# A change to a kernel

A Trainium2 kernel in Tile for eight cores. Each change is traced through the code before it is run; then its result is given, and at the end why.

## The inputs

From the reference program:

~~~python
D_MODEL = 1024
BATCH = 1
SEQ = 512
DEPTH = 1
DIFF_HEADS = 4
DIFF_QK_DIM = 64
DIFF_V_DIM = 2 * DIFF_QK_DIM
DIFF_WIDTH = DIFF_HEADS * DIFF_V_DIM
MOBA_HEADS = 8
MOBA_HEAD_DIM = 64
MOBA_WIDTH = MOBA_HEADS * MOBA_HEAD_DIM
MOBA_BLOCK = 256
MOBA_TOPK = 3
MOBA_Q_CHUNK = 16
MIX_WIDTH = DIFF_WIDTH + MOBA_WIDTH
IN_WIDTH = 4 * DIFF_WIDTH + 4 * MOBA_WIDTH
N_BUCKETS = 32
MAX_DISTANCE = 128
N_BIAS_HEADS = DIFF_HEADS + MOBA_HEADS
Q_BLOCK = 128
NORM_EPS = 1e-6
SUBLN_EPS = 1e-5
NEG = -1e30
kernel_name = "hymba_diff_moba_hybrid"
_drawn_inputs = setup_float32
def setup_float32(seed: int = 0) -> dict:
    key = jax.random.key(0)
    ks = jax.random.split(key, 8)
    x = jax.random.normal(ks[0], (BATCH, SEQ, D_MODEL), jnp.float32)
    norm_pre_g = 1.0 + 0.02 * jax.random.normal(ks[1], (DEPTH, D_MODEL), jnp.float32)
    w_in = jax.random.normal(ks[2], (DEPTH, D_MODEL, IN_WIDTH), jnp.float32) * D_MODEL ** -0.5
    diff_lambda = 0.1 * jax.random.normal(ks[3], (DEPTH, 4, DIFF_QK_DIM), jnp.float32)
    diff_subln_g = 1.0 + 0.02 * jax.random.normal(ks[4], (DEPTH, DIFF_V_DIM), jnp.float32)
    w_out = jax.random.normal(ks[5], (DEPTH, MIX_WIDTH, D_MODEL), jnp.float32) * MIX_WIDTH ** -0.5
    norm_post_g = 1.0 + 0.02 * jax.random.normal(ks[6], (DEPTH, D_MODEL), jnp.float32)
    rel_bias = 0.2 * jax.random.normal(ks[7], (N_BUCKETS, N_BIAS_HEADS), jnp.float32)
    return {"x": x, "norm_pre_g": norm_pre_g, "w_in": w_in, "diff_lambda": diff_lambda,
            "diff_subln_g": diff_subln_g, "w_out": w_out, "norm_post_g": norm_post_g,
            "rel_bias": rel_bias}
def setup_float32(seed=0):
    import zlib
    import numpy as np
    out = dict(_drawn_inputs(seed))
    spreads = {}
    factors = {'diff_lambda': 8.0, 'diff_subln_g': 4.119, 'norm_post_g': 3.88}
    for name, (base, spread) in spreads.items():
        noise = np.random.default_rng([zlib.crc32(name.encode()), seed]).standard_normal(out[name].shape)
        drawn = base * np.exp(spread * noise) if base else spread * noise
        out[name] = __import__('jax').numpy.asarray(drawn.astype(out[name].dtype))
    for name, factor in factors.items():
        out[name] = (out[name] * factor).astype(out[name].dtype)
    return out
def setup_inputs():
    return {k: jnp.asarray(v).astype(jnp.bfloat16) for k, v in setup_float32(0).items()}
~~~

## The kernel

This version passes the check below.

~~~python
import math
import numpy as np
from concourse import bass, mybir
F32 = mybir.dt.float32
BF16 = mybir.dt.bfloat16
ALU = mybir.AluOpType
ACT = mybir.ActivationFunctionType
GROUPS = [list(range(8))]
NEG = -1.0e30
N_BUCKETS, MAX_DISTANCE = 32, 128
def input_shard_spec():
    return {"w_in": (None, None, "core_a")}
def _bucket(n):
    n = np.maximum(n, 0)
    exact = N_BUCKETS // 2
    nf = np.maximum(n, 1).astype(np.float32)
    large = exact + (
        np.log(nf / np.float32(exact), dtype=np.float32)
        / np.float32(math.log(MAX_DISTANCE / exact))
        * np.float32(N_BUCKETS - exact)
    ).astype(np.int32)
    return np.where(n < exact, n, np.minimum(large, N_BUCKETS - 1))
def _bias_table():
    dist = np.arange(255, -128, -1)
    t = np.zeros((33, 383), np.float32)
    ok = dist >= 0
    t[_bucket(dist)[ok], np.nonzero(ok)[0]] += 1.0
    t[31, ok] -= 1.0
    t[32, ~ok] = 1.0
    return t
def _role_table():
    t = np.zeros((8, 27), np.float32)
    for r in range(8):
        diff = r < 4
        t[r, :3] = [-0.5, 1.0, 0.0] if diff else [0.0, 0.0, 1.0]
        for c in range(2):
            t[r, 3 + 12 * c + (r if diff else 2 * r - 4 + c)] = 1.0
    return t
def kernel(tc, ins, outs):
    with (
        tc.sbuf_pool(name="const", bufs=1) as cp,
        tc.sbuf_pool(name="work", bufs=2) as wp,
        tc.psum_pool(name="psA", bufs=5) as psA,
        tc.psum_pool(name="psP", bufs=2) as psP,
        tc.psum_pool(name="psO", bufs=1) as psO,
        tc.manual_schedule(),
    ):
        hT = [cp.tile([128, 2, 4, 8, 32], BF16, name=f"hT{c}") for c in range(2)]
        oT = [cp.tile([128, 8, 32], BF16, name=f"oT{c}") for c in range(2)]
        gat = [cp.tile([128, 8, 256], BF16, name=f"gat{c}") for c in range(2)]
        with tc.collective(
            replica_groups=GROUPS, shared_outs=[t[:] for t in hT + oT + gat], sems=8
        ) as cc:
            _body(tc, ins, outs[0], cp, wp, psA, psP, psO, cc, hT, oT, gat)
def _body(tc, ins, out, cp, wp, psA, psP, psO, cc, hT, oT, gat):
    nc = tc.nc
    x, w_in, w_out = ins["x"], ins["w_in"], ins["w_out"]
    bias_tab = nc.inline_tensor(_bias_table(), name="bias_tab")
    role_tab = nc.inline_tensor(_role_table(), name="role_tab")
    LAM0 = 0.8 - 0.6 * math.exp(0.0)
    AX = mybir.AxisListType.X
    def const(value, name, dtype=F32, shape=(128, 1)):
        t = cp.tile(list(shape), dtype, name=name)
        nc.vector.memset(t[:], value)
        return t
    xt = cp.tile([128, 2, 256], BF16, name="xt")
    w = cp.tile([128, 8, 4, 128], BF16, name="w")
    wo = cp.tile([128, 8, 1024], BF16, name="wo")
    w_view = w_in[0].rearrange("(n p h) (i c) -> p n (h i) c", n=4, h=2, i=4)
    def load_w(eng, col, n):
        eng.dma_start(
            out=w[:, 2 * n : 2 * n + 2].rearrange("p h i c -> p (h i) c"),
            in_=w_view[:, n, :, bass.ds(col, 128)],
        )
    nc.scalar.preload_act_table_set("natural_log_exp_and_others")
    pid_s = nc.sync.partition_id()
    pid_a = nc.scalar.partition_id()
    x_view = x[0].rearrange("(c r) (n f) -> n r c f", c=2, n=4)
    row0 = nc.sync.snap(pid_s * 32)
    nc.sync.dma_start(out=xt[:, 0, :], in_=x_view[:, bass.ds(row0, 32), 0, :])
    row_a = nc.scalar.snap(pid_a * 32)
    nc.scalar.dma_start(out=xt[:, 1, :], in_=x_view[:, bass.ds(row_a, 32), 1, :])
    col_a = nc.scalar.snap((pid_a % 4) * 128)
    load_w(nc.scalar, col_a, 0)
    g_pre = cp.tile([128, 8], BF16, name="g_pre")
    nc.sync.dma_start(
        out=g_pre[:].rearrange("p (n h) -> p n h", h=2),
        in_=ins["norm_pre_g"][0].rearrange("(n p h) -> p n h", n=4, h=2),
        allow_slow_non_contiguous=True,
    )
    col_s = nc.sync.snap((pid_s % 4) * 128)
    load_w(nc.sync, col_s, 1)
    role = cp.tile([128, 27], F32, name="role")
    nc.sync.dma_start(out=role[:], in_=role_tab[bass.ds(pid_s, 1), :].broadcast_to([128, 27]))
    relb = cp.tile([32, 12], BF16, name="relb")
    nc.sync.dma_start(out=relb[:], in_=ins["rel_bias"][:, :])
    btab = cp.tile([33, 383], F32, name="btab")
    nc.sync.dma_start(out=btab[:], in_=bias_tab[:])
    load_w(nc.sync, col_s, 2)
    ones = const(1.0, "ones", BF16, (128, 128))
    one = const(1.0, "one")
    ident = cp.tile([128, 128], BF16, name="ident")
    nc.gpsimd.affine_select(
        out=ident[:], in_=ones[:], pattern=[[-1, 128]], compare_op=ALU.is_equal,
        fill=0.0, base=0, channel_multiplier=1,
    )
    junkw = const(0.0, "junkw", BF16, (128, 512))
    eps6 = const(1e-6, "eps6")
    eps5 = const(1e-5, "eps5")
    mean = const(1.0 / 128.0, "mean", BF16, (128, 128))
    relb16 = cp.tile([33, 2], BF16, name="relb16")
    nc.vector.memset(relb16[32:33, :], NEG)
    qz = [cp.tile([128, 2, 256], BF16, name=f"qz{c}") for c in range(2)]
    for c in range(2):
        nc.vector.memset(qz[c][64:128, 0, :], 0.0)
        nc.vector.memset(qz[c][0:64, 1, :], 0.0)
    id32 = cp.tile([128, 32], F32, name="id32")
    nc.vector.tensor_reduce(
        out=id32[:], in_=ident[:].rearrange("p (n a) -> p a n", n=4), axis=AX, op=ALU.add
    )
    comb = cp.tile([128, 4, 32], BF16, name="comb")
    nc.vector.tensor_scalar(
        out=comb[:], in0=id32[:].unsqueeze(1).broadcast_to([128, 4, 32]),
        scalar1=1.0 / 1024.0, scalar2=None, op0=ALU.mult,
    )
    comb2 = comb[:].rearrange("p n a -> p (n a)")
    def heat(k, n=512):
        for _ in range(k):
            hw = psO.tile([128, 512], F32, name="o")
            nc.tensor.matmul(hw[:, 0:n], lhsT=ones[:], rhs=junkw[:, 0:n], start=True, stop=True)
    def power(name, ss, eps, expo):
        t = wp.tile(list(ss.shape), F32, name=name + "_t")
        nc.scalar.activation(t[:], ss, ACT.Ln, bias=eps[:])
        r = wp.tile(list(ss.shape), F32, name=name + "_r")
        nc.scalar.activation(r[:], t[:], ACT.Exp, scale=expo)
        return r
    heat(5)
    ssx = wp.tile([128, 2], BF16, name="ssx")
    junk = wp.tile([128, 2, 256], F32, name="xj")
    with nc.allow_low_precision(reason="partial sums of squares feed a bf16 matmul"):
        nc.scalar.activation(junk[:, 0, :], xt[:, 0, :], ACT.Square, accum_out=ssx[:, 0:1])
        nc.vector.tensor_tensor_reduce(
            out=junk[:, 1, :], in0=xt[:, 1, :], in1=xt[:, 1, :], scale=1.0, scalar=0.0,
            op0=ALU.mult, op1=ALU.add, accum_out=ssx[:, 1:2],
        )
    sx = psA.tile([128, 2], F32, name="bank")
    nc.tensor.matmul(sx[:], lhsT=comb2, rhs=ssx[:], start=True, stop=True)
    heat(1, 256)
    rx = power("rx", sx[:], eps6, -0.5)
    hs = [cp.tile([128, 2, 4, 32], BF16, name=f"hs{c}") for c in range(2)]
    tps = []
    for c in range(2):
        dx = wp.tile([128, 128], BF16, name="dx")
        nc.vector.tensor_scalar(
            out=dx[:], in0=ident[:], scalar1=rx[:, c : c + 1], scalar2=None, op0=ALU.mult
        )
        tp = psP.tile([128, 2, 128], F32, name="pt")
        tps.append(tp)
        for hh in range(2):
            nc.tensor.matmul(
                tp[:, hh, :], lhsT=xt[:, c, hh::2], rhs=dx[:],
                start=(hh == 0), stop=True, skip_group_check=True,
            )
    def share(c):
        nc.vector.tensor_tensor(
            out=hs[c][:], in0=tps[c][:].rearrange("p h (n a) -> p h n a", n=4),
            in1=g_pre[:].rearrange("p (n h) -> p h n", h=2).unsqueeze(3).broadcast_to([128, 2, 4, 32]),
            op=ALU.mult,
        )
        dst = hT[c][:].rearrange("p h n r a -> p (h n) r a")
        inc = cc.remote_dma_broadcast_einops(
            dst, hs[c][:].rearrange("p h n a -> p (h n) a"),
            remote_sem=cc.sems[c], repeat="R p f a -> S p f R a",
        )
        cc.wait_inc(cc.sems[c], inc, acquire=[dst])
    share(0)
    nc.vector.tensor_copy(w[0:1, 6:8, 0, 0:1], hs[0][0:1, :, 0, 0:1])
    load_w(nc.sync, col_s, 3)
    pick = wp.tile([32, 2, 12], F32, name="pick")
    nc.vector.tensor_tensor(
        out=pick[:], in0=relb[:].unsqueeze(1).broadcast_to([32, 2, 12]),
        in1=role[0:32, 3:27].rearrange("p (c h) -> p c h", c=2), op=ALU.mult,
    )
    with nc.allow_low_precision(reason="one of the twelve terms is nonzero"):
        nc.vector.tensor_reduce(out=relb16[0:32, :], in_=pick[:], axis=AX, op=ALU.add)
    share(1)
    btab16 = cp.tile([33, 383], BF16, name="btab16")
    nc.scalar.copy(btab16[:], btab[:])
    heat(4)
    vp = psA.tile([2, 383], F32, name="bank")
    nc.tensor.matmul(vp[:], lhsT=relb16[:], rhs=btab16[:], start=True, stop=True)
    vec = cp.tile([2, 383], BF16, name="vec")
    nc.scalar.copy(vec[:], vp[:])
    bS = cp.tile([128, 2, 256], BF16, name="bS")
    for c in range(2):
        src = vec[c : c + 1, 127:128]
        nc.scalar.dma_start(
            out=bS[:, c, :], in_=bass.AP(src.tensor, src.offset, [src.ap[0], [-1, 128], [1, 256]])
        )
    heat(2, 256)
    lamp = cp.tile([128, 4, 64], BF16, name="lamp")
    nc.sync.dma_start(out=lamp[:], in_=ins["diff_lambda"][0:1].broadcast_to([128, 4, 64]))
    subg = cp.tile([128, 1], BF16, name="subg")
    nc.sync.dma_start(
        out=subg[:], in_=ins["diff_subln_g"][0:1, :].rearrange("o p -> p o"),
        allow_slow_non_contiguous=True,
    )
    gpost = cp.tile([128, 256], BF16, name="gpost")
    for n in range(4):
        nc.sync.dma_start(
            out=gpost[32 * n : 32 * n + 32, :],
            in_=ins["norm_post_g"][0:1, 256 * n : 256 * n + 256].broadcast_to([32, 256]),
        )
    expo, flag, nflag = (role[:, k : k + 1] for k in range(3))
    lprod = cp.tile([128, 2, 64], F32, name="lprod")
    nc.gpsimd.tensor_tensor(out=lprod[:], in0=lamp[:, 0::2, :], in1=lamp[:, 1::2, :], op=ALU.mult)
    lsum = cp.tile([128, 2], F32, name="lsum")
    nc.vector.tensor_reduce(out=lsum[:], in_=lprod[:], axis=AX, op=ALU.add)
    lexp = cp.tile([128, 2], F32, name="lexp")
    nc.scalar.activation(lexp[:], lsum[:], ACT.Exp)
    ml = cp.tile([128, 1], F32, name="ml")
    nc.gpsimd.tensor_tensor(out=ml[:], in0=lexp[:, 1:2], in1=lexp[:, 0:1], op=ALU.subtract)
    nc.gpsimd.tensor_scalar(
        out=ml[:], in0=ml[:], scalar1=-LAM0, scalar2=flag, op0=ALU.add, op1=ALU.mult
    )
    nc.gpsimd.tensor_tensor(out=ml[:], in0=ml[:], in1=nflag, op=ALU.add)
    gscale = cp.tile([128, 1], F32, name="gscale")
    nc.gpsimd.tensor_scalar(
        out=gscale[:], in0=subg[:], scalar1=1.0 - LAM0, scalar2=flag, op0=ALU.mult, op1=ALU.mult
    )
    nc.gpsimd.tensor_tensor(out=gscale[:], in0=gscale[:], in1=nflag, op=ALU.add)
    nc.vector.tensor_copy(wo[0:1, :, 0:1], hT[0][0:1, 0, 0, :, 0:1])
    for t in range(8):
        nc.sync.dma_start(out=wo[:, t], in_=w_out[0, 128 * t : 128 * t + 128, :])
    kT = [cp.tile([128, 256], BF16, name=f"kT{c}") for c in range(2)]
    v1 = [cp.tile([128, 2, 2, 128], BF16, name=f"v1{c}") for c in range(2)]
    gate = [cp.tile([128, 256], F32, name=f"gate{c}") for c in range(2)]
    ogT = [cp.tile([128, 256], BF16, name=f"ogT{c}") for c in range(2)]
    fin = [cp.tile([128, 256], BF16, name=f"fin{c}") for c in range(2)]
    st = {}
    def hrow(c, k):
        return hT[c][:, k % 2, k // 2].rearrange("p r a -> p (r a)")
    def proj_qk(c, ks=range(8)):
        if 0 in ks:
            st["qk", c] = psA.tile([128, 2, 256], F32, name="bank")
        qk = st["qk", c]
        for k in ks:
            for sec in (1, 0):
                nc.tensor.matmul(
                    qk[:, sec, :], lhsT=w[:, k, sec, :], rhs=hrow(c, k),
                    start=(k == 0 and sec == 1), stop=(k == 7), skip_group_check=True,
                )
    def keep_qk(c):
        qk = st.pop(("qk", c))
        nc.scalar.copy(kT[c][:], qk[:, 1, :])
        nc.scalar.activation(qz[c][0:64, 0, :], qk[0:64, 0, :], ACT.Copy, scale=0.125)
        nc.vector.tensor_scalar(
            out=qz[c][64:128, 1, :], in0=qk[64:128, 0, :], scalar1=0.125, scalar2=None, op0=ALU.mult
        )
    def proj_v(c, ks=range(8)):
        if 0 in ks:
            st["vg", c] = psA.tile([128, 2, 256], F32, name="bank")
        vg = st["vg", c]
        for k in ks:
            for b in range(2):
                nc.tensor.matmul(
                    vg[:, 0, 128 * b : 128 * b + 128],
                    lhsT=hrow(c, k)[:, 128 * b : 128 * b + 128], rhs=w[:, k, 2, :],
                    start=(k == 0 and b == 0), stop=(k == 7), skip_group_check=True,
                )
    def keep_v(c):
        v = st["vg", c][:, 0, :].rearrange("p (b h e) -> p b h e", b=2, h=2)
        nc.scalar.activation(v1[c][:, :, 0, 0:64], v[:, :, 0, :], ACT.Copy)
        nc.scalar.activation(v1[c][:, :, 0, 64:128], v[:, :, 1, :], ACT.Copy, scale=flag)
        nc.vector.tensor_scalar(
            out=v1[c][:, :, 1, 0:64], in0=v[:, :, 0, :], scalar1=flag, scalar2=None, op0=ALU.mult
        )
        nc.vector.tensor_copy(v1[c][:, :, 1, 64:128], v[:, :, 1, :])
    def proj_g(c, ks=range(8)):
        vg = st["vg", c]
        for k in ks:
            nc.tensor.matmul(
                vg[:, 1, :], lhsT=w[:, k, 3, :], rhs=hrow(c, k),
                start=False, stop=(k == 7), skip_group_check=True,
            )
    def keep_g(c):
        z = st.pop(("vg", c))[:, 1, :]
        e = wp.tile([128, 256], F32, name="ge")
        nc.scalar.activation(e[:], z, ACT.Exp, scale=-1.0)
        l = wp.tile([128, 256], F32, name="gl")
        nc.scalar.activation(l[:], e[:], ACT.Ln, bias=one[:])
        sg = wp.tile([128, 256], F32, name="gs")
        nc.scalar.activation(sg[:], l[:], ACT.Exp, scale=-1.0)
        st["zg", c] = (z, sg)
    def gates(c):
        z, sg = st.pop(("zg", c))
        nc.vector.scalar_tensor_tensor(
            out=gate[c][:], in0=z, scalar=gscale[:, 0:1], in1=sg[:], op0=ALU.mult, op1=ALU.mult
        )
    def scores(i):
        n = 128 * (i + 1)
        ch, b0 = i // 2, 128 * (i % 2)
        if i < 2:
            bank = psA.tile([128, 2, n], F32, name="bank")
            s = [bank[:, c, :] for c in range(2)]
        else:
            bank = None
            s = [psA.tile([128, 512], F32, name="bank")[:, 0:n] for c in range(2)]
        st["s", i] = (bank, s)
        for c in range(2):
            for kc in range(ch + 1):
                m = min(256, n - 256 * kc)
                nc.tensor.matmul(
                    s[c][:, 256 * kc : 256 * kc + m], lhsT=qz[ch][:, c, b0 : b0 + 128],
                    rhs=kT[kc][:, 0:m], start=(kc == 0 and (c == 0 or i > 1)), stop=False,
                    skip_group_check=True,
                )
            m = min(256, n)
            nc.tensor.matmul(
                s[c][:, n - m : n], lhsT=ident[:], rhs=bS[:, c, 256 - m : 256], start=False, stop=True,
                skip_group_check=True,
            )
    def soft(i):
        n = 128 * (i + 1)
        bank, s = st.pop(("s", i))
        nm = wp.tile([128, 2], F32, name="nm")
        sums = wp.tile([128, 2], F32, name="sums")
        p = wp.tile([128, 2, 512], BF16, name="p")
        st["p", i] = (p, sums)
        if bank is not None:
            nc.vector.tensor_reduce(out=nm[:], in_=bank[:], axis=AX, op=ALU.max, negate=True)
        for c in range(2):
            if bank is None:
                nc.vector.tensor_reduce(
                    out=nm[:, c : c + 1], in_=s[c], axis=AX, op=ALU.max, negate=True
                )
            nc.scalar.activation(
                p[:, c, 0:n], s[c], ACT.Exp, bias=nm[:, c : c + 1], accum_out=sums[:, c : c + 1]
            )
    def norm(i):
        p, sums = st.pop(("p", i))
        rec = wp.tile([128, 2], F32, name="rec")
        dg = wp.tile([128, 2, 128], BF16, name="dg")
        st["pd", i] = (p, dg)
        for c in range(2):
            nc.vector.reciprocal(rec[:, c : c + 1], sums[:, c : c + 1])
            nc.vector.tensor_scalar(
                out=dg[:, c, :], in0=ident[:], scalar1=rec[:, c : c + 1],
                scalar2=ml[:, 0:1] if c else 1.0, op0=ALU.mult, op1=ALU.mult,
            )
    def turn(i, engines):
        p, dg = st.pop(("pd", i))
        pts = wp.tile([128, 4, 2, 128], BF16, name="pts")
        st["pts", i] = pts
        for j0, eng in zip(range(0, i + 1, 2), engines):
            j1 = min(j0 + 2, i + 1)
            pt = psP.tile([128, 2, 2, 128], F32, name="pt")
            for c in range(2):
                for j in range(j0, j1):
                    nc.tensor.matmul(
                        pt[:, j - j0, c, :], lhsT=p[:, c, 128 * j : 128 * j + 128], rhs=dg[:, c, :],
                        start=(j == j0 and c == 0), stop=True, skip_group_check=True,
                    )
            if eng == "D":
                nc.vector.tensor_copy(pts[:, j0:j1], pt[:, 0 : j1 - j0])
            else:
                nc.scalar.copy(pts[:, j0:j1], pt[:, 0 : j1 - j0])
    def mix(i):
        ch, b0 = i // 2, 128 * (i % 2)
        pts = st.pop(("pts", i))
        if i % 2 == 0:
            st["o", ch] = psO.tile([128, 512], F32, name="o")
        a = st["o", ch][:, b0 : b0 + 128]
        for j in range(i + 1):
            for c in range(2):
                nc.tensor.matmul(
                    a, lhsT=v1[j // 2][:, j % 2, c, :], rhs=pts[:, j, c, :],
                    start=(j == 0 and c == 0), stop=(j == i and c == 1), skip_group_check=True,
                )
    def rms(ch, b0, m):
        o = st["o", ch]
        a, ms = o[:, b0 : b0 + m], o[:, 256 + b0 : 256 + b0 + m]
        sq = wp.tile([128, m], BF16, name="sq")
        nc.scalar.activation(sq[:], a, ACT.Square)
        nc.tensor.matmul(ms, lhsT=mean[:], rhs=sq[:], start=True, stop=True, skip_group_check=True)
        x1 = wp.tile([128, m], F32, name="x1")
        nc.vector.tensor_tensor(out=x1[:], in0=a, in1=gate[ch][:, b0 : b0 + m], op=ALU.mult)
        rs = power("rs", ms, eps5, expo)
        st["r", ch, b0] = (x1, rs, m)
    def gated(ch, b0):
        x1, rs, m = st.pop(("r", ch, b0))
        nc.vector.tensor_tensor(out=ogT[ch][:, b0 : b0 + m], in0=x1[:], in1=rs[:], op=ALU.mult)
    def swap(ph):
        inc = cc.remote_dma_broadcast_einops(
            oT[ph][:], ogT[ph][:], remote_sem=cc.sems[2 + ph], rearrange="R p (S a) -> S p R a",
        )
        cc.wait_inc(cc.sems[2 + ph], inc, acquire=[oT[ph][:]])
    def project_out(ph):
        y = psA.tile([128, 512], F32, name="bank")
        st["y", ph] = y
        for r in range(8):
            for n in range(4):
                nc.tensor.matmul(
                    y[32 * n : 32 * n + 32, 0:256], lhsT=oT[ph][:, r, :],
                    rhs=wo[:, r, 256 * n : 256 * n + 256], start=(r == 0), stop=(r == 7),
                    tile_position=(0, 32 * n),
                )
    def close(ph):
        y = st.pop(("y", ph))
        ysq = wp.tile([128, 256], BF16, name="yj")
        ssy = wp.tile([128, 1], BF16, name="ssy")
        with nc.allow_low_precision(reason="partial sums of squares feed a bf16 matmul"):
            nc.scalar.activation(ysq[:], y[:, 0:256], ACT.Square, accum_out=ssy[:])
        yg = wp.tile([128, 256], F32, name="yg")
        nc.vector.tensor_tensor(out=yg[:], in0=y[:, 0:256], in1=gpost[:], op=ALU.mult)
        nc.tensor.matmul(y[:, 256:257], lhsT=comb2, rhs=ssy[:], start=True, stop=True)
        ry = power("ry", y[:, 256:257], eps6, -0.5)
        o_view = out[0].rearrange("(h r a) c -> h a r c", h=2, r=8)
        nc.vector.scalar_tensor_tensor(
            out=fin[ph][:], in0=yg[:], scalar=ry[:, 0:1], in1=xt[:, ph, :], op0=ALU.mult, op1=ALU.add
        )
        for half in range(2):
            part = slice(64 * half, 64 * half + 64)
            sem = cc.sems[4 + 2 * ph + half]
            inc = cc.remote_dma_broadcast_einops(
                gat[ph][part], fin[ph][part], remote_sem=sem, repeat="R p f -> S p R f"
            )
            cc.wait_inc(sem, inc, acquire=[gat[ph][part]])
            for n in (2 * half, 2 * half + 1):
                nc.sync.dma_start(
                    out=o_view[ph, :, :, 256 * n : 256 * n + 256], in_=gat[ph][32 * n : 32 * n + 32]
                )
    early, late = range(6), range(6, 8)
    proj_qk(0, early)
    proj_v(0, early)
    proj_g(0, early)
    proj_qk(0, late)
    keep_qk(0)
    proj_v(0, late)
    proj_g(0, late)
    keep_v(0)
    scores(0)
    soft(0)
    scores(1)
    soft(1)
    proj_qk(1)
    norm(0)
    norm(1)
    keep_qk(1)
    turn(0, "D")
    turn(1, "A")
    proj_v(1)
    scores(2)
    keep_v(1)
    keep_g(0)
    soft(2)
    scores(3)
    mix(0)
    mix(1)
    gates(0)
    rms(0, 0, 256)
    soft(3)
    gated(0, 0)
    swap(0)
    norm(2)
    proj_g(1)
    turn(2, "DA")
    norm(3)
    keep_g(1)
    mix(2)
    project_out(0)
    gates(1)
    turn(3, "DA")
    rms(1, 0, 128)
    mix(3)
    close(0)
    gated(1, 0)
    rms(1, 128, 128)
    gated(1, 128)
    swap(1)
    project_out(1)
    close(1)
~~~

## The check

Each version is built for the chip and then run in the instruction-level simulator with its race detector on. The run must end, and the outputs must be finite and agree with the reference within bounds. A version can fail by a data race, a semaphore race, a deadlock, NaN or inf, wrong values, a read of memory that it has not written, or a refusal by the build. The simulator fills memory that was never written with NaN and refuses most reads of bytes that still belong to an earlier tile. Tile gives a tile its slot at its first write; tiles of one tag take their slots in the order in which the code first writes them, while other ready work may be reordered; a deadlock over slots is found when the kernel is built. The race detector takes semaphore waits and drains, with what follows from them, as order. Queue order serves between TensorE's matmuls and transposes, except in the row-tile case below; on another engine it does not order a compute instruction's write after an earlier compute instruction's read, whatever the distance. It also counts as data races, when nothing orders them, two engines on one PSUM bank and 32-partition quadrant, reads included; two matmuls from different row tiles of one tiling mode into one bank and quadrant; and two Pool instructions in which different Q7 cores both read or both write the same 16 partitions, the cores being counted from each operand's start partition. A wait on an engine's compute instruction covers its earlier compute instructions. Most reads of SBUF or PSUM bytes last written under another tensor's name are refused, padding included.

## Change 1, to the kernel above

~~~diff
--- before.py
+++ after.py
@@ -64,39 +64,33 @@
         nc.vector.memset(t[:], value)
         return t
     xt = cp.tile([128, 2, 256], BF16, name="xt")
-    w = cp.tile([128, 8, 4, 128], BF16, name="w")
+    w = cp.tile([128, 4, 8, 128], BF16, name="w")
     wo = cp.tile([128, 8, 1024], BF16, name="wo")
-    w_view = w_in[0].rearrange("(n p h) (i c) -> p n (h i) c", n=4, h=2, i=4)
-    def load_w(eng, col, n):
-        eng.dma_start(
-            out=w[:, 2 * n : 2 * n + 2].rearrange("p h i c -> p (h i) c"),
-            in_=w_view[:, n, :, bass.ds(col, 128)],
-        )
+    w_view = w_in[0].rearrange("(t p) (i c) -> p t i c", p=128, i=4)
+    def load_w(eng, col, sec):
+        eng.dma_start(out=w[:, sec], in_=w_view[:, :, sec, bass.ds(col, 128)])
     nc.scalar.preload_act_table_set("natural_log_exp_and_others")
     pid_s = nc.sync.partition_id()
     pid_a = nc.scalar.partition_id()
     x_view = x[0].rearrange("(c r) (n f) -> n r c f", c=2, n=4)
     row0 = nc.sync.snap(pid_s * 32)
-    nc.sync.dma_start(out=xt[:, 0, :], in_=x_view[:, bass.ds(row0, 32), 0, :])
-    row_a = nc.scalar.snap(pid_a * 32)
-    nc.scalar.dma_start(out=xt[:, 1, :], in_=x_view[:, bass.ds(row_a, 32), 1, :])
+    for c in range(2):
+        nc.sync.dma_start(out=xt[:, c, :], in_=x_view[:, bass.ds(row0, 32), c, :])
     col_a = nc.scalar.snap((pid_a % 4) * 128)
-    load_w(nc.scalar, col_a, 0)
+    load_w(nc.scalar, col_a, 1)
     g_pre = cp.tile([128, 8], BF16, name="g_pre")
     nc.sync.dma_start(
-        out=g_pre[:].rearrange("p (n h) -> p n h", h=2),
-        in_=ins["norm_pre_g"][0].rearrange("(n p h) -> p n h", n=4, h=2),
+        out=g_pre[:], in_=ins["norm_pre_g"][0].rearrange("(t p) -> p t", p=128),
         allow_slow_non_contiguous=True,
     )
+    load_w(nc.scalar, col_a, 0)
     col_s = nc.sync.snap((pid_s % 4) * 128)
-    load_w(nc.sync, col_s, 1)
     role = cp.tile([128, 27], F32, name="role")
     nc.sync.dma_start(out=role[:], in_=role_tab[bass.ds(pid_s, 1), :].broadcast_to([128, 27]))
     relb = cp.tile([32, 12], BF16, name="relb")
     nc.sync.dma_start(out=relb[:], in_=ins["rel_bias"][:, :])
     btab = cp.tile([33, 383], F32, name="btab")
     nc.sync.dma_start(out=btab[:], in_=bias_tab[:])
-    load_w(nc.sync, col_s, 2)
     ones = const(1.0, "ones", BF16, (128, 128))
     one = const(1.0, "one")
     ident = cp.tile([128, 128], BF16, name="ident")
@@ -124,9 +118,9 @@
         scalar1=1.0 / 1024.0, scalar2=None, op0=ALU.mult,
     )
     comb2 = comb[:].rearrange("p n a -> p (n a)")
+    hw = psO.tile([128, 512], F32, name="o")
     def heat(k, n=512):
         for _ in range(k):
-            hw = psO.tile([128, 512], F32, name="o")
             nc.tensor.matmul(hw[:, 0:n], lhsT=ones[:], rhs=junkw[:, 0:n], start=True, stop=True)
     def power(name, ss, eps, expo):
         t = wp.tile(list(ss.shape), F32, name=name + "_t")
@@ -134,36 +128,33 @@
         r = wp.tile(list(ss.shape), F32, name=name + "_r")
         nc.scalar.activation(r[:], t[:], ACT.Exp, scale=expo)
         return r
-    heat(5)
-    ssx = wp.tile([128, 2], BF16, name="ssx")
-    junk = wp.tile([128, 2, 256], F32, name="xj")
+    hs = [cp.tile([128, 2, 4, 32], BF16, name=f"hs{c}") for c in range(2)]
+    heat(6)
+    ssx = [wp.tile([128, 1], BF16, name=f"ssx{c}") for c in range(2)]
     with nc.allow_low_precision(reason="partial sums of squares feed a bf16 matmul"):
-        nc.scalar.activation(junk[:, 0, :], xt[:, 0, :], ACT.Square, accum_out=ssx[:, 0:1])
+        xj = wp.tile([128, 256], F32, name="xj")
+        nc.scalar.activation(xj[:], xt[:, 0, :], ACT.Square, accum_out=ssx[0][:])
+        xj = wp.tile([128, 256], F32, name="xj")
         nc.vector.tensor_tensor_reduce(
-            out=junk[:, 1, :], in0=xt[:, 1, :], in1=xt[:, 1, :], scale=1.0, scalar=0.0,
-            op0=ALU.mult, op1=ALU.add, accum_out=ssx[:, 1:2],
-        )
-    sx = psA.tile([128, 2], F32, name="bank")
-    nc.tensor.matmul(sx[:], lhsT=comb2, rhs=ssx[:], start=True, stop=True)
-    heat(1, 256)
-    rx = power("rx", sx[:], eps6, -0.5)
-    hs = [cp.tile([128, 2, 4, 32], BF16, name=f"hs{c}") for c in range(2)]
-    tps = []
+            out=xj[:], in0=xt[:, 1, :], in1=xt[:, 1, :], scale=1.0, scalar=0.0,
+            op0=ALU.mult, op1=ALU.add, accum_out=ssx[1][:],
+        )
     for c in range(2):
+        sx = psP.tile([128, 512], F32, name="pt")
+        nc.tensor.matmul(sx[:, 256:257], lhsT=comb2, rhs=ssx[c][:], start=True, stop=True)
+        heat(1, 256)
+        rx = power("rx", sx[:, 256:257], eps6, -0.5)
         dx = wp.tile([128, 128], BF16, name="dx")
         nc.vector.tensor_scalar(
-            out=dx[:], in0=ident[:], scalar1=rx[:, c : c + 1], scalar2=None, op0=ALU.mult
-        )
-        tp = psP.tile([128, 2, 128], F32, name="pt")
-        tps.append(tp)
+            out=dx[:], in0=ident[:], scalar1=rx[:, 0:1], scalar2=None, op0=ALU.mult
+        )
         for hh in range(2):
             nc.tensor.matmul(
-                tp[:, hh, :], lhsT=xt[:, c, hh::2], rhs=dx[:],
-                start=(hh == 0), stop=True, skip_group_check=True,
-            )
-    def share(c):
+                sx[:, 128 * hh : 128 * hh + 128], lhsT=xt[:, c, 128 * hh : 128 * hh + 128],
+                rhs=dx[:], start=(hh == 0), stop=True, skip_group_check=True,
+            )
         nc.vector.tensor_tensor(
-            out=hs[c][:], in0=tps[c][:].rearrange("p h (n a) -> p h n a", n=4),
+            out=hs[c][:], in0=sx[:, 0:256].rearrange("p (h n a) -> p h n a", h=2, n=4),
             in1=g_pre[:].rearrange("p (n h) -> p h n", h=2).unsqueeze(3).broadcast_to([128, 2, 4, 32]),
             op=ALU.mult,
         )
@@ -173,8 +164,8 @@
             remote_sem=cc.sems[c], repeat="R p f a -> S p f R a",
         )
         cc.wait_inc(cc.sems[c], inc, acquire=[dst])
-    share(0)
-    nc.vector.tensor_copy(w[0:1, 6:8, 0, 0:1], hs[0][0:1, :, 0, 0:1])
+    nc.vector.tensor_copy(w[0:1, 2:4, 0, 0:1], hs[1][0:1, :, 0, 0:1])
+    load_w(nc.sync, col_s, 2)
     load_w(nc.sync, col_s, 3)
     pick = wp.tile([32, 2, 12], F32, name="pick")
     nc.vector.tensor_tensor(
@@ -183,10 +174,9 @@
     )
     with nc.allow_low_precision(reason="one of the twelve terms is nonzero"):
         nc.vector.tensor_reduce(out=relb16[0:32, :], in_=pick[:], axis=AX, op=ALU.add)
-    share(1)
     btab16 = cp.tile([33, 383], BF16, name="btab16")
     nc.scalar.copy(btab16[:], btab[:])
-    heat(4)
+    heat(2)
     vp = psA.tile([2, 383], F32, name="bank")
     nc.tensor.matmul(vp[:], lhsT=relb16[:], rhs=btab16[:], start=True, stop=True)
     vec = cp.tile([2, 383], BF16, name="vec")
@@ -197,7 +187,7 @@
         nc.scalar.dma_start(
             out=bS[:, c, :], in_=bass.AP(src.tensor, src.offset, [src.ap[0], [-1, 128], [1, 256]])
         )
-    heat(2, 256)
+    heat(2)
     lamp = cp.tile([128, 4, 64], BF16, name="lamp")
     nc.sync.dma_start(out=lamp[:], in_=ins["diff_lambda"][0:1].broadcast_to([128, 4, 64]))
     subg = cp.tile([128, 1], BF16, name="subg")
@@ -240,19 +230,22 @@
     st = {}
     def hrow(c, k):
         return hT[c][:, k % 2, k // 2].rearrange("p r a -> p (r a)")
-    def proj_qk(c, ks=range(8)):
-        if 0 in ks:
-            st["qk", c] = psA.tile([128, 2, 256], F32, name="bank")
-        qk = st["qk", c]
-        for k in ks:
-            for sec in (1, 0):
-                nc.tensor.matmul(
-                    qk[:, sec, :], lhsT=w[:, k, sec, :], rhs=hrow(c, k),
-                    start=(k == 0 and sec == 1), stop=(k == 7), skip_group_check=True,
-                )
-    def keep_qk(c):
+    def proj_k(c):
+        qk = psA.tile([128, 2, 256], F32, name="bank")
+        st["qk", c] = qk
+        for k in range(8):
+            nc.tensor.matmul(
+                qk[:, 1, :], lhsT=w[:, 1, k, :], rhs=hrow(c, k), start=(k == 0), stop=(k == 7),
+                skip_group_check=True,
+            )
+        nc.scalar.copy(kT[c][:], qk[:, 1, :])
+    def proj_q(c):
         qk = st.pop(("qk", c))
-        nc.scalar.copy(kT[c][:], qk[:, 1, :])
+        for k in range(8):
+            nc.tensor.matmul(
+                qk[:, 0, :], lhsT=w[:, 0, k, :], rhs=hrow(c, k), start=False, stop=(k == 7),
+                skip_group_check=True,
+            )
         nc.scalar.activation(qz[c][0:64, 0, :], qk[0:64, 0, :], ACT.Copy, scale=0.125)
         nc.vector.tensor_scalar(
             out=qz[c][64:128, 1, :], in0=qk[64:128, 0, :], scalar1=0.125, scalar2=None, op0=ALU.mult
@@ -265,7 +258,7 @@
             for b in range(2):
                 nc.tensor.matmul(
                     vg[:, 0, 128 * b : 128 * b + 128],
-                    lhsT=hrow(c, k)[:, 128 * b : 128 * b + 128], rhs=w[:, k, 2, :],
+                    lhsT=hrow(c, k)[:, 128 * b : 128 * b + 128], rhs=w[:, 2, k, :],
                     start=(k == 0 and b == 0), stop=(k == 7), skip_group_check=True,
                 )
     def keep_v(c):
@@ -280,7 +273,7 @@
         vg = st["vg", c]
         for k in ks:
             nc.tensor.matmul(
-                vg[:, 1, :], lhsT=w[:, k, 3, :], rhs=hrow(c, k),
+                vg[:, 1, :], lhsT=w[:, 3, k, :], rhs=hrow(c, k),
                 start=False, stop=(k == 7), skip_group_check=True,
             )
     def keep_g(c):
@@ -430,53 +423,49 @@
                 nc.sync.dma_start(
                     out=o_view[ph, :, :, 256 * n : 256 * n + 256], in_=gat[ph][32 * n : 32 * n + 32]
                 )
-    early, late = range(6), range(6, 8)
-    proj_qk(0, early)
-    proj_v(0, early)
-    proj_g(0, early)
-    proj_qk(0, late)
-    keep_qk(0)
-    proj_v(0, late)
-    proj_g(0, late)
-    keep_v(0)
+    proj_k(0)
+    proj_q(0)
+    proj_k(1)
     scores(0)
     soft(0)
     scores(1)
     soft(1)
-    proj_qk(1)
+    proj_q(1)
     norm(0)
     norm(1)
-    keep_qk(1)
+    proj_v(0)
+    keep_v(0)
+    scores(2)
+    scores(3)
     turn(0, "D")
     turn(1, "A")
+    soft(2)
     proj_v(1)
-    scores(2)
-    keep_v(1)
-    keep_g(0)
-    soft(2)
-    scores(3)
     mix(0)
     mix(1)
+    proj_g(0)
+    soft(3)
+    keep_v(1)
+    norm(2)
+    turn(2, "DA")
+    keep_g(0)
     gates(0)
     rms(0, 0, 256)
-    soft(3)
+    norm(3)
     gated(0, 0)
     swap(0)
-    norm(2)
+    turn(3, "DA")
     proj_g(1)
-    turn(2, "DA")
-    norm(3)
+    mix(2)
     keep_g(1)
-    mix(2)
-    project_out(0)
     gates(1)
-    turn(3, "DA")
     rms(1, 0, 128)
     mix(3)
-    close(0)
     gated(1, 0)
     rms(1, 128, 128)
+    project_out(0)
     gated(1, 128)
     swap(1)
+    close(0)
     project_out(1)
     close(1)
~~~

### Trace

1. Hunks in order.
 - `w` becomes `[128, 4, 8, 128]`. `load_w` takes a section. Rows of `w_in` and of `norm_pre_g` become `(t p)`. Both `xt` halves go on the sync queue; sections 1 and 0 of `w` on the scalar queue.
 - `hw` becomes one tile of tag "o".
 - `ssx` splits into two [128,1] tiles and `xj` into two tiles. The statistics `sx` move from tag "bank" to tag "pt" and share that bank with the transpose. `share` is inlined into the loop.
 - The dummy copy targets `w[0:1, 2:4, 0, 0:1]` from `hs[1]`, followed by the loads of sections 2 and 3.
 - Heat counts change.
 - `proj_qk`/`keep_qk` become `proj_k`/`proj_q`. `proj_v` and `proj_g` reindex `w`.
 - The call order at the end is rewritten.

2. Do the feature indices still agree? `xt` partition 32n+r holds row r, features 256n+f. `lhsT=xt[:, c, 128 * hh : 128 * hh + 128]` with a diagonal `dx` gives output partition p = feature 256n+128hh+p, column 32n+r. `hrow(c, k)` takes `k % 2` as hh and `k // 2` as n, so feature 128k+p. `w[:, sec, k, :]` row is 128t+p with t=k.
 - Trips: k=0 gives 0+p both ways; k=5 gives n=2, hh=1, 640+p; k=7 gives 896+p.
 - `g_pre[p, t]` is feature 128t+p and is read as `"p (n h) -> p h n"`, t=2n+h. The contraction is unchanged in value.

3. Shapes of the DMAs. `w[:, sec]` is [128,8,128]; `w_view[:, :, sec, ds(col,128)]` is [128,8,128], innermost run contiguous. `g_pre[:]` is [128,8] against a strided [128,8], 1024 two-byte elements, with the slow flag given. The SBUF side takes partitions from dim 0, as the Trainium skill's SBUF page requires. All four sections are loaded: 1 and 0 on scalar, 2 and 3 on sync.

4. Dummy copy: source `hs[1][0:1, :, 0, 0:1]` is [1,2,1], target [1,2,1]. It touches sections 2 and 3 at t=0, column 0. The later `load_w(nc.sync, col_s, 2)` and `3` overwrite these bytes, and Tile orders write after write on `w`. `hs[1]` is written in the loop's second trip, before the copy. No stale element is left.

5. Could one `hw` for all heats block the "o" slot? Its first write is in `heat(6)` and its last in the second `heat(2)`. The next "o" tile is first written in `mix(0)`, after all heats. Nothing reads `hw`, and all writes are TensorE at full rows. The slot frees in time.

6. The statistics in the transpose bank. Trip c=0: the matmul into `sx[:, 256:257]` starts a group, and Ln reads that column. `dx` depends on `rx`, so the transpose at hh=0 follows the read. Its `start=True` clears the bits of all 512 columns over the four quadrants, then writes 0:128. hh=1 has start False and finds bits of 128:256 clear, so it overwrites. Column 256 keeps its data but nobody reads it again.
 - VectorE reads only `sx[:, 0:256]`, all written. Columns 257 on are never read.
 - `heat(1, 256)` is in the other bank. Trip c=1 takes the second "pt" slot. The third "pt" tile is in `turn(0)`, after both reads.
 - `rx` is now [128,1], used as `rx[:, 0:1]`; `rx_t`, `rx_r` and `dx` each have two tiles for two slots.

7. `ssx[c]` is bf16 [128,1], accumulated inside `allow_low_precision`, then rhs of N=1 against the bf16 `comb2`. Types match. `xj` has two tiles in two slots, one on ScalarE, one on VectorE. No shared bytes.

8. Written bits in the split projections. `proj_k`: start at k=0 clears the whole bank, then columns 256:512 are accumulated to k=7. ScalarE copies `qk[:, 1, :]`. `proj_q`: start False throughout into columns 0:256. Are those bits clear? Only columns 256:512 were set since the start, so k=0 overwrites and k=1..7 add, as the Trainium skill's PSUM page describes. For c=1, `scores(0)`, `scores(1)` come between, in other banks, and qk1 is still held. Does the ScalarE read collide with the matmuls of `proj_q`? Both are accesses to one PSUM tile by two engines; Tile serializes same-bank pairs within a tensor. `proj_g` likewise writes 256:512 of the bank whose bits `proj_v`'s k=0, b=0 start cleared.

9. Slots of "bank", five. First writes in order: vp, qk0, qk1, s0, s1, vg0, s2a, s2b, s3a, s3b, vg1, y0, y1.
 - vg0: vp was released by the `vec` copy.
 - Before `scores(2)`: qk0, qk1, s0, s1 all have their last readers in earlier code (`proj_q(0)`, `proj_q(1)`, `soft(0)`, `soft(1)`), four free slots. s2a, s2b, s3a, s3b fill them: with vg0, exactly five.
 - vg1 in `proj_v(1)` follows `soft(2)`, which releases s2a and s2b.
 - y0 comes after `soft(3)` and `gates(0)`.
 Would a strict rotation fail, putting vg1 on vg0's slot? Rotation in the passing code (sx, vp, qk0, vg0, s0, s1, qk1, vg1, s2a) would put s2a on vg0's slot. vg0 is freed only by `gates(0)`, behind `soft(2)`'s VectorE reduce, which needs s2a. That version passes, so rotation is not the rule; allocation is from free slots, and one is free here.

10. "work" slots, two each.
 - `p`: 2 and 3 are first written in `soft(2)`, `soft(3)`, after `turn(0)` and `turn(1)` read 0 and 1.
 - `sums`: 0 and 1 are read in `norm(0)`, `norm(1)`, before `soft(2)`.
 - `dg`: `norm(2)` follows both turns.
 - `pts`: `turn(2)` and `turn(3)` follow `mix(0)`, `mix(1)`.
 - `gs`: consumed by `gates(0)` before `keep_g(1)`.
 - `x1` and `rs_r`: the third set in `rms(1, 128, 128)` follows `gated(0, 0)`.
 No allocation precedes the release it needs.

11. Data order of the new call list.
 - `scores(0)` has kT0, qz0 and bS; `scores(2)` and `scores(3)` have kT1 from `proj_k(1)` and qz1 from `proj_q(1)`.
 - `mix(0)` has v1[0]; `mix(2)` has v1[1] from `keep_v(1)`. `gates` precedes each `rms`.
 - The dictionary keys hold: "qk" is set in `proj_k` and popped in `proj_q`; "vg" is used by `keep_v`, then popped by `keep_g` after `proj_g`.
 - "o": the ch 1 tile starts in `mix(2)`, after `rms(0, 0, 256)`. `rms(1, 0, 128)` starts its mean group before `mix(3)`, when the `mix(2)` sum is complete.
 No deleted name (`share`, `tps`, `early`, `keep_qk`) remains.

12. Exchanges: sems 0 and 1 in the loop, 2 and 3 in the swaps, 4 to 7 in `close`. Each is incremented once per core and waited once. All cores run swap(0), swap(1), close(0), close(1) in the same order, and each send precedes its wait, so no cyclic wait between cores forms. `project_out(0)` reads `oT[0]` after the acquire in `swap(0)`.

13. Weighing: no fault was found. The riskiest new access is `proj_q` accumulating with no start flag into a bank that ScalarE has just read; `start=(k == 0)` in `proj_k`, clearing the whole bank, and Tile's same-bank ordering close it. Next is the five-bank peak at `scores(3)`, which fits exactly. The forecast is that the check will pass; the remaining doubt is slot choice in the allocator.

Verdict before the run: it passes the check (chance of passing: 88 in 100).

### Result

The version passed the check.

## Why change 1 passed

A near version read memory that it had not written, or went out of bounds:

~~~text
concourse.bass_interp.WorkerFailure: Worker process crashed during simulation: 1 (exit code 1), 2 (exit code 1), 3 (exit code 1), 4 (exit code 1), 5 (exit code 1), 6 (exit code 1), 7 (exit code 1), 8 (exit code 1)
Worker 1 raised RuntimeError: Attempt to read data for sbuf tensor gate1_264 (id: 60) accessed memory that's uninitialized
(The other workers' errors are in this exception's `raised`, and on stderr.)
~~~

From that version to this one:

~~~diff
--- before.py
+++ after.py
@@ -459,7 +459,7 @@
     mix(2)
     keep_g(1)
+    gates(1)
     rms(1, 0, 128)
     mix(3)
-    gates(1)
     gated(1, 0)
     rms(1, 128, 128)
~~~

The place most easily broken is the rewritten call list, where `rms(1, 0, 128)` needs a gate that another call makes. Its `nc.vector.tensor_tensor(out=x1[:], in0=a, in1=gate[ch][:, b0 : b0 + m], op=ALU.mult)` reads columns 0 to 127 of `gate[1]`. The only writer of that tile is the `scalar_tensor_tensor` in `gates(1)`, which writes all 256 columns. Here `gates(1)` stands between `keep_g(1)` and `rms(1, 0, 128)`, so the tile has a writer first and Tile orders the read behind it.

The near version differs in one line: `gates(1)` came after `mix(3)`, behind `rms(1, 0, 128)`. Tile adds waits for earlier accesses but supplies no writer that the code has not yet issued. The read therefore met memory that nothing had filled, and the message names `gate1_264` as "uninitialized". The rule is the check's own, confirmed by the message.

The other risks close as well. `proj_k` clears the bank's written bits, not its data, at `start=(k == 0)`, so `proj_q`, with `start=False`, overwrites columns 0 to 255 first and then adds, as the Trainium skill's PSUM page states. The five "bank" slots are all full at `scores(3)`, and `soft(2)` frees two before `proj_v(1)`.

On a chip. No chip run of this version is shown, and a pass in the simulator leaves that open.

The trace in hindsight. The forecast was right. Step 11 decided it with "`gates` precedes each `rms`", the very order that the near version broke. Step 13 ranked the start-free accumulation of `proj_q` as riskiest and did not name the gate; the near version broke at the gate.

Step 12 is false in "Each is incremented once per core and waited once": each sender adds 2 to every receiver's semaphore, 16 in all or 32 for a Shared destination, and `cc.wait_inc` by default executes no wait itself, while later accesses to the `acquire=` buffer are held for the count.

Step 9 inferred free-slot allocation from the earlier kernel's pass. Recounted, strict rotation would put vg1 on vg0's slot here too, so this pass settles that doubt.

To carry over. When a list of helper calls is reordered, check for each call that every tile it reads has its writing call earlier in the list, column range included: Tile orders a read only behind writes already issued.
